# A change to a kernel

A Trainium2 kernel in raw Bass. Each change is traced through the code before it is run; then its result is given, and at the end why.

## The inputs

From the reference program:

~~~python
D_MODEL = 1024
BATCH = 1
SEQ = 512
DEPTH = 1
DEC_BATCH = 8
DEC_SEQ = 4
PAST_LEN = 1024
PAGE_SIZE = 128
HEAD_DIM = 64
NSA_WIDTH = 3 * D_MODEL // 4
NSA_HEADS = NSA_WIDTH // HEAD_DIM
NSA_GROUPS = 2
NSA_HPG = NSA_HEADS // NSA_GROUPS
CMP_LEN = 32
CMP_STRIDE = 16
CMP_HID = 64
SLC_BLOCK = 64
N_SELECT = 16
WINDOW = 512
Q_BLOCK = 64
FORCE_SCORE = 1e4
RWKV_WIDTH = 3 * D_MODEL // 4
RWKV_HEAD_DIM = 64
RWKV_HEADS = RWKV_WIDTH // RWKV_HEAD_DIM
DECAY_LORA = 64
ICL_LORA = 64
GATE_LORA = 128
RWKV_SPLITS = (RWKV_WIDTH, RWKV_WIDTH, RWKV_WIDTH, DECAY_LORA, ICL_LORA, GATE_LORA)
RWKV_PROJ = 3 * RWKV_WIDTH + DECAY_LORA + ICL_LORA + GATE_LORA
GN_EPS = 64e-5
MEM_TOKENS = 256
MEM_HEADS = 4
MEM_WIDTH = D_MODEL // 2
MEM_HEAD_DIM = MEM_WIDTH // MEM_HEADS
N_BRANCHES = 3
D_FF = ((-(-8 * D_MODEL // 3) + 255) // 256) * 256
NSA_KV_COLS = 3 * 2 * NSA_GROUPS * HEAD_DIM
RMS_EPS = 1e-6
kernel_name = 'nsa_rwkv7_memory_hybrid_step'
~~~

The reference program's inputs, by name, type and shape:

~~~text
x_prompt: float32 [1, 512, 1024]
x_sample: float32 [8, 4, 1024]
cache_cmp_k: float32 [1, 80, 128, 2, 64]
cache_cmp_v: float32 [1, 80, 128, 2, 64]
cache_slc_k: float32 [1, 80, 128, 2, 64]
cache_slc_v: float32 [1, 80, 128, 2, 64]
cache_win_k: float32 [1, 8, 512, 2, 64]
cache_win_v: float32 [1, 8, 512, 2, 64]
state_rwkv_shift: float32 [1, 8, 2560]
state_rwkv_wkv: float32 [1, 8, 12, 64, 64]
cache_mem_k: float32 [1, 8, 256, 4, 128]
cache_mem_v: float32 [1, 8, 256, 4, 128]
page_table: int32 [8, 8]
mem_prompt: float32 [1, 256, 1024]
attn_norm: float32 [1, 1024]
w_in: float32 [1, 1024, 7716]
cmp_pe_k: float32 [1, 32, 64]
cmp_w1_k: float32 [1, 2048, 64]
cmp_b1_k: float32 [1, 64]
cmp_w2_k: float32 [1, 64, 64]
cmp_pe_v: float32 [1, 32, 64]
cmp_w1_v: float32 [1, 2048, 64]
cmp_b1_v: float32 [1, 64]
cmp_w2_v: float32 [1, 64, 64]
rwkv_mu: float32 [1, 2560]
rwkv_w0: float32 [1, 768]
rwkv_w2: float32 [1, 64, 768]
rwkv_a0: float32 [1, 768]
rwkv_a2: float32 [1, 64, 768]
rwkv_g2: float32 [1, 128, 768]
rwkv_kk: float32 [1, 768]
rwkv_ka: float32 [1, 768]
rwkv_rk: float32 [1, 12, 64]
rwkv_ln_g: float32 [1, 768]
rwkv_ln_b: float32 [1, 768]
mem_norm: float32 [1, 1024]
w_mem_kv: float32 [1, 1024, 1024]
w_o_nsa: float32 [1, 768, 1024]
w_o_rwkv: float32 [1, 768, 1024]
w_o_mem: float32 [1, 512, 1024]
w_out: float32 [1, 1024, 1024]
ffn_norm: float32 [1, 1024]
w_gate: float32 [1, 1024, 2816]
w_up: float32 [1, 1024, 2816]
w_down: float32 [1, 2816, 1024]
final_norm: float32 [1024]
~~~

## The kernel

This version passes the check below. Parts that the changes do not touch are left out, as marked.

~~~python
import numpy as np
from contextlib import ExitStack
import concourse.bass as bass
# ... lines 4 to 9 stand in the diff
P = 128
D = 1024
KT = D // P
TP, TS = 512, 32
T = TP + TS
HALF_T = T // 2
QT = TP // P
HD = 64
NG, HPG = 2, 6
NB, NQ = 8, 4
MEM_H, MEM_T = 4, 256
PAST, PAGE = 1024, 128
# ... lines 22 to 24 left out
CMP = 16
NC_P = TP // CMP - 1
NC_S = PAST // CMP - 1
PAIRS = 6
C = 64
NCH = TP // C
# ... lines 31 to 36 left out
T_Q, T_KV, T_MQ, N_IN = 0, 6, 12, 16
R_R, R_K, R_V, R_LORA, R_GD, N_RW = 0, 6, 12, 18, 19, 20
T_CK, T_CV, T_SK, T_SV, T_WK, T_WV = range(T_KV, T_KV + 6)
# ... lines 40 to 50 left out
SEG = {}
def _segments():
    at = 0
# ... lines 54 to 65 left out
        lo, hi = SEG[name]
# ... lines 67 to 122 left out
    at = np.cumsum([0, 768, 768, 36, 2560, 512, 3072])
# ... lines 124 to 147 left out
    w1 = np.stack([f(f"cmp_w1_{n}")[0].reshape(2, CMP, HD, HD).transpose(2, 1, 0, 3) for n in "kv"], 1)
# ... lines 149 to 204 left out
def bc(ap, axis, n):
    a = ap.unsqueeze(axis)
    shape = list(a.shape)
    shape[axis] = n
    return a.to_broadcast(shape)
class Steps:
    def __init__(self, engine, sem):
        self.engine, self.sem, self.base, self.n, self.it = engine, sem, 0, 0, None
    def loop(self, it, each):
        self.it, self.each, self.start = it, each, self.base + self.n
        self.base, self.n = self.start, 0
    def end(self, times):
        assert self.n == self.each, (self.n, self.each)
        self.base, self.n, self.it = self.start + times * self.each, 0, None
# ... lines 219 to 221 left out
        at = self.base + self.n
        self.engine.wait_ge(self.sem, at if self.it is None else self.it * self.each + at)
def program(nc, A):
    with ExitStack() as ctx:
        def sb(name, shape, dt=F32):
            return ctx.enter_context(nc.sbuf_tensor("sb_" + name, shape, dt))
        def sem(name):
            return ctx.enter_context(nc.semaphore(name))
        acc = [ctx.enter_context(nc.psum_tensor(f"acc{n}", [P, 2, 512], F32)) for n in range(4)]
# ... lines 231 to 235 left out
        onsaT = sb("onsaT", [P, HPG, T])
        omemT = sb("omemT", [P, MEM_H, T])
        gates_tm = sb("gates_tm", [P, QT + 1, 36])
        gates_s = sb("gates_s", [36, TS])
        stat = sb("stat", [P, 24])
        work = sb("work", [P, 35200])
        at = [0]
        def region(start, *shape):
            if start is None:
                start = at[0]
            n = int(np.prod(shape))
            at[0] = start + n
            assert at[0] <= 35200, at[0]
            ap = work[:, start:start + n]
            names = "abcd"[:len(shape)]
            if len(shape) == 1:
                return ap
            return ap.rearrange(f"p ({' '.join(names)}) -> p {' '.join(names)}",
                                **dict(zip(names[1:], shape[1:])))
        def const(name, rows=P):
            lo, hi = SEG[name]
            return cst[0:rows, lo:hi]
        def v(name, k, n=1):
            return vec[:, VEC[name] + k:VEC[name] + k + n]
        ident = const("ident")
        qT = region(0, 6, T)
        kvT = region(None, 6, T)
        mqT = region(None, 4, T)
        in_all = region(0, N_IN, T)
        att0 = at[0]
        mem_tm = region(att0 + 8 * D + KT * MEM_T, 2, D)
        w1 = region(None, 2, CMP, P)
        w1_rows = region(None, 2, 16, HD)
        pe_cols = region(None, 2, 16)
        b1 = region(None, 2)
        w2 = region(None, 2, HD)
        att1 = at[0]
        v_tm = region(att0, 2, QT + 1, P)
        mkT = region(None, MEM_H, MEM_T)
        u_sb = region(None, NG, 2, TS)
# ... lines 276 to 293 stand in the diff
        v_pages = region(None, 4, NPG, P)
# ... lines 295 to 320 left out
        zT = region(None, PAIRS, T)
        R_BT = at[0]
# ... lines 323 to 333 left out
        gd_sig = region(32800, T)
        lw_g = region(None, 6 * P)
        fill_now = region(None, 2, T)
# ... lines 337 to 343 stand in the diff
        memT = region(None, KT, MEM_T)
        mem_rows = region(None, 2, D)
        assert at[0] <= scan0 + 16 * T
# ... lines 347 to 352 left out
        XX = region(None, 2, 2, 2 * 3 * C).rearrange("p q s (x k c) -> p q s x k c", x=2, c=C)
# ... lines 354 to 359 left out
        S = region(None, PAIRS, C)
        wT_s = region(None, PAIRS, TS)
        assert at[0] <= 32800
        S_s = region(R_V * T, NB, PAIRS, C)
        S_out = region(R_K * T, PAIRS, NB, C)
# ... lines 365 to 376 left out
        consts_in, x_in = sem("consts_in"), [sem("x_in"), sem("mem_x_in")]
        w_in_slot = [sem(f"w_in_slot{n}") for n in range(RING)]
# ... lines 379 to 385 stand in the diff
        rw_in, rw_evicted, mixed = map(sem, ("rw_in", "rw_evicted", "mixed"))
        lo_act, lo_mm, lo_out, kn_sq, kn_mm, kn_max, kn_inv, ex_in, ex_out, bo_in, bo_mm, bo_out, prep_done = map(
            sem, ("lo_act", "lo_mm", "lo_out", "kn_sq", "kn_mm", "kn_max", "kn_inv", "ex_in", "ex_out",
                  "bo_in", "bo_mm", "bo_out", "prep_done"))
        staged, tb_mm, tv_mm, bk_rows, v_rows, gram_mm, gram_out, xt_made, x_mm, x_out, y_mm, y_out = map(
            sem, ("staged", "tb_mm", "tv_mm", "bk_rows", "v_rows", "gram_mm", "gram_out", "xt_made", "x_mm", "x_out",
                  "y_mm", "y_out"))
        w_mm, w_out, u_mm, u_out, u_out_odd, o_mm, s_mm, s_out, yt_out, s_zero = map(
            sem, ("w_mm", "w_out", "u_mm", "u_out", "u_out_odd", "o_mm", "s_mm", "s_out", "yt_out", "s_zero"))
        fill_mm, fill_out = sem("fill_mm"), sem("fill_out")
# ... lines 396 to 403 stand in the diff
            sem, ("mg_sig", "mg_mm", "mg_part", "xT_in", "x1_added", "sqT_made", "sqT_summed", "rms_inv",
                  "hf_done", "gu_act", "ff_done", "dn_mm"))
        ids_in = spread_in = sem("ids_in")
        k_in, v_in = [sem("k_in0"), sem("k_in1")], sem("v_in")
        (su_mm, su_done, sp_mm, sp_done, sk_mm, sk_done, sv_done, ss_a, ss_b, ss_act, ss_dve, sq_done, sg_mm, sg_done) = map(
            sem, ("su_mm", "su_done", "sp_mm", "sp_done", "sk_mm", "sk_done", "sv_done", "ss_a", "ss_b", "ss_act",
                  "ss_dve", "sq_done", "sg_mm", "sg_done"))
        sx_max, sx_exp, si_in, si_mm, st_mm, st_dve, st_act, so_mm, so_done, sf_mm, sf_done = map(
            sem, ("sx_max", "sx_exp", "si_in", "si_mm", "st_mm", "st_dve", "st_act", "so_mm", "so_done", "sf_mm",
# ... lines 413 to 426 stand in the diff
        ms_s, ms_max, ms_exp, ms_turn, ms_copied, ms_pv, ms_done = (
            cs_mm, cs_shift, cs_exp, cs_turn, cs_copied, cs_out, cs_o)
        MA, MS = NG * QT, NG * QT + QT
        n_stored = [0]
        N_FILL = N_IN + 3 * KT
        PLAN, PLANNED = {}, [0]
        def plan(key, steps):
            PLAN[key] = (PLANNED[0], PLANNED[0] + steps)
            PLANNED[0] += steps
        def filled(key):
# ... lines 437 to 453 stand in the diff
        assert PLANNED[0] == 2 * KT * N_FILL
# ... lines 455 to 465 left out
        block = ctx.enter_context(nc.Block())
# ... lines 467 to 473 stand in the diff
                if wait is not None:
                    sp.wait_ge(slot_used, wait)
                sp.dma_start(ring[:, s, :], A["w_stream"][n]).then_inc(w_in_slot[s], 16)
# ... lines 477 to 549 left out
        def _(pool):
# ... lines 551 to 588 left out
            pool.wait_ge(staged, NCH + 1)
# ... lines 590 to 609 stand in the diff
            pool.wait_ge(mem_stored, 16)
            pool.dma_start(mem_tm, A["mem_kv"].rearrange("(n p) d -> p n d", p=P)).then_inc(mem_back, 16)
# ... lines 612 to 634 left out
        def _(pe):
# ... lines 636 to 640 left out
            def settle():
                pe.sem_inc(pe_passed, 1)
# ... lines 643 to 679 left out
            def tokens(a, lhsT, rhs):
                for b in range(2):
                    mm = pe.matmul(acc[a][:, b, 0:HALF_T], lhsT, rhs[:, b * HALF_T:(b + 1) * HALF_T], start=True, stop=True)
                return mm
            fill_w = [None]
            def fill(key):
                for at_ in range(*PLAN.get(key, (0, 0))):
                    f, step = divmod(at_, 2 * KT)
                    half, k = divmod(step, KT)
                    if step == 0:
                        fill_w[0] = weights(S_IN + f)
                    if k == 0 and f:
                        pe.wait_ge(fill_out, 2 * f + half - 1)
                    mm = pe.matmul(acc[3][:, half, 0:HALF_T], fill_w[0][:, k, :], hT[:, k, half * HALF_T:(half + 1) * HALF_T],
                                   start=k == 0, stop=k == KT - 1)
                    if step == KT - 1:
                        mm.then_inc(fill_mm, 1)
                    elif step == 2 * KT - 1:
                        mm.then_inc(slot_used, 1)
# ... lines 699 to 715 left out
            for i in range(PAIRS):
# ... lines 717 to 719 left out
                    pe.wait_ge(bo_out, i)
# ... lines 721 to 726 stand in the diff
                return slice(0, n), slice(n, 2 * n)
# ... lines 728 to 877 left out
            fill((NCH, 9))
            pe.wait_ge(u_out, NCH + 1)
            pe.wait_ge(u_out_odd, NCH + 1)
# ... lines 881 to 910 stand in the diff
                for t in range(QT + 1):
                    rows = P if t < QT else TS
                    mm = pe.transpose(acc[n][0:rows, t // QT, t % QT * P:t % QT * P + P],
# ... lines 914 to 920 stand in the diff
                                   start=n == 0, stop=n == 15)
            mm.then_inc(cp_mm, 1)
            for kind, tile in enumerate((T_CK, T_CV)):
# ... lines 924 to 953 left out
            for u, (g, t) in enumerate(CMP_UNITS):
# ... lines 955 to 968 left out
                for r in range(HPG):
                    mm = pe.transpose(o[:, r, :], c_prob[:, r, :], ident)
                mm.then_inc(cs_turn, 1)
                fill(("cmp", u, 1))
# ... lines 973 to 1059 stand in the diff
            o = acc[0][:].rearrange("p a (n t) -> p (a n) t", t=TS)
            for n in range(3 * HPG):
# ... lines 1062 to 1259 left out
        def _(act):
# ... lines 1261 to 1263 left out
            for i in range(2):
                act.dma_start(x_tm[:, 5 + i, :], A["mem_x"][i * P:(i + 1) * P]).then_inc(x_in[1], 16)
            own = Steps(act, act_own)
            act.wait_ge(means, 1)
            for i, (rows, *_) in enumerate(NORM):
# ... lines 1269 to 1275 stand in the diff
            act.activation(gates_s[:], acc[2][0:36, 1, 0:TS], ACT.Sigmoid).then_inc(gates_done, 1)
            act.wait_ge(slot_used, S_RW)
# ... lines 1278 to 1280 left out
            h2 = lambda a: a.rearrange("p (b t) -> p b t", b=2)
# ... lines 1282 to 1286 left out
            def evict(key):
                for h in range(*(x // KT for x in PLAN.get(key, (0, 0)))):
                    f, half = h // 2, h % 2
                    if half:
                        act.wait_ge(slot_used, S_IN + f + 1)
                    else:
                        act.wait_ge(fill_mm, f + 1)
                        if f >= 2:
                            act.wait_ge(spilled[f % 2], f // 2 * 16)
                    scale = HD ** -0.5 if f < T_KV else P ** -0.5 if T_MQ <= f < N_IN else 1.0
                    act.activation(fill_now[:, f % 2, half * HALF_T:(half + 1) * HALF_T], acc[3][:, half, 0:HALF_T],
                                   ACT.Copy, scale=scale).then_inc(fill_out, 1)
# ... lines 1299 to 1314 left out
            for i in range(PAIRS):
                ins = act.activation(k_norm[:, i, :], k_norm[:, i, :], ACT.Ln)
# ... lines 1317 to 1330 stand in the diff
            def x_copy(c, n, l, first, last):
                act.wait_ge(x_mm, solved(c) + l + 1)
                for x in range(first, last):
                    ins = act.activation(XX[0:2 * n, c % 2, :, x, :, 0:n],
# ... lines 1335 to 1382 left out
            evict((NCH, 10))
            def gn_square(i):
# ... lines 1385 to 1402 stand in the diff
                act.activation(hid[0:HD, kind, :, 0:NC_P],
                               acc[3][0:HD, 0, kind * 2 * TS:(kind + 1) * 2 * TS].rearrange("p (g n) -> p g n", g=NG)[:, :, 0:NC_P],
                               ACT.Gelu_apprx_tanh, bias=pre_bias[0:HD, kind:kind + 1]).then_inc(cp_done, 1)
            for u, (g, t) in enumerate(CMP_UNITS):
                act.wait_ge(cs_shift, u + 1)
                act.activation(c_prob, c_shift, ACT.Exp).then_inc(cs_exp, 1)
# ... lines 1409 to 1468 stand in the diff
                    n, rows = half * 4 + b, slice(b * 32, (b + 1) * 32)
                    act.wait_ge(ss_a, n + 1)
                    for g in range(NG):
                        ins = act.activation(scores[rows, g, S0:S0 + PAST], acc[g][rows].rearrange("p a c -> p (a c)"),
# ... lines 1473 to 1475 left out
                    for kind in range(2):
                        ins = act.activation(hid_s[0:HD, kind, :, 0:NC_S],
# ... lines 1478 to 1531 left out
        def _(dve):
            own = Steps(dve, dve_own)
            own(dve.memset(stat[:], 1.0))
            dve.memset(stat[:, 20:21], RMS_EPS)
            dve.memset(stat[:, 21:22], GN_EPS).then_inc(means, 1)
# ... lines 1537 to 1543 stand in the diff
            for i, (rows, t0, dst, gain) in enumerate(NORM):
                dve.wait_ge(turned, i + 1)
# ... lines 1546 to 1548 left out
            h2 = lambda a: a.rearrange("p (b t) -> p b t", b=2)
# ... lines 1550 to 1659 left out
            def uv_split(i):
                if i >= 2:
                    dve.wait_ge(uvb_used, i - 1)
                for e in range(2):
# ... lines 1664 to 1695 stand in the diff
                ins = dve.tensor_copy(v_tm[0:TS, n, QT, :], acc[n][0:TS, 1, 0:P])
            ins.then_inc(rows_done, 2)
            dve.wait_ge(cp_mm, 1)
            dve.wait_ge(cmp_in, 96)
# ... lines 1700 to 1709 left out
            for u, (g, t) in enumerate(CMP_UNITS):
# ... lines 1711 to 1720 left out
                own(dve.tensor_tensor(c_prob, c_prob, bc(const("cmp01")[:, t * NC_P:(t + 1) * NC_P], 1, HPG), ALU.mult))
                dve.tensor_tensor(c_prob, c_prob, bc(small[:, 16:16 + HPG], 2, NC_P), ALU.mult).then_inc(cs_prob, 1)
# ... lines 1723 to 1790 stand in the diff
            dve.memset(q_half, 0.0)
            own(dve.memset(imp, 0.0))
            with dve.Fori(0, 2) as half:
                own.loop(half, 15)
                dve.wait_ge(ss_b, half * 4)
                for g in range(NG):
                    gs = slice(g * HD, (g + 1) * HD)
                    ins = dve.tensor_copy(q_half[gs, g, :, 0:HPG * NQ].rearrange("p b (r q) -> p b r q", q=NQ),
# ... lines 1799 to 1945 left out
~~~

## The check

Each version is built for the chip and then run in the instruction-level simulator with its race detector on. The run must end, and the outputs must be finite and agree with the reference within bounds. A version can fail by a data race, a semaphore race, a deadlock, NaN or inf, wrong values, a read of memory that it has not written, or a refusal by the build. The simulator fills memory that was never written with NaN and refuses most reads of bytes that still belong to an earlier tile. The race detector takes semaphore waits and drains, with what follows from them, as order. Queue order serves between TensorE's matmuls and transposes, except in the row-tile case below; on another engine it does not order a compute instruction's write after an earlier compute instruction's read, whatever the distance. It also counts as data races, when nothing orders them, two engines on one PSUM bank and 32-partition quadrant, reads included; two matmuls from different row tiles of one tiling mode into one bank and quadrant; and two Pool instructions in which different Q7 cores both read or both write the same 16 partitions, the cores being counted from each operand's start partition. A wait on an engine's compute instruction covers its earlier compute instructions. Most reads of SBUF or PSUM bytes last written under another tensor's name are refused, padding included.

## Change 1, to the kernel above

~~~diff
--- before.py
+++ after.py
@@ -4,6 +4,7 @@
 from concourse import mybir
 F32 = mybir.dt.float32
 I32 = mybir.dt.int32
+BF16 = mybir.dt.bfloat16
 ALU = mybir.AluOpType
 ACT = mybir.ActivationFunctionType
 AX = mybir.AxisListType.X
@@ -276,18 +277,18 @@
         hid = region(None, 2, NG, TS)
         kcT = region(None, TS)
         vc = region(None, P)
-        q_now = region(None, TP)
         c_shift = region(None, HPG, NC_P)
         c_prob = region(None, HPG, NC_P)
         c_probT = region(None, HPG, P)
-        q_pad = [q_now, c_probT.rearrange("p a c -> p (a c)")[:, 0:TP]]
-        o_tm = region(None, QT, HPG, P)
+        bf_ident = region(None, P // 2).bitcast(BF16)
+        bf_causal = region(None, P // 2).bitcast(BF16)
+        m_probT = [region(None, MEM_H * 2, P) for _ in range(2)]
         assert at[0] <= att0 + 8 * D
-        probs = region(att1, 2, 2, TP)
-        probsT = region(att1 + 4 * TP, 2, TP)
+        probs = region(att1, 3, 2, TP)
+        probsT = region(None, 2, 2, TP)
         m_prob = region(None, MEM_H, MEM_T)
-        m_probs = [m_prob, probs.rearrange("p a b c -> p (a b c)")[:, 0:MEM_H * MEM_T].rearrange("p (h t) -> p h t", h=MEM_H)]
-        m_probT = region(None, MEM_H * 2, P)
+        m_probs = [m_prob, region(None, MEM_H, MEM_T)]
+        assert at[0] <= 34656
         small = sb("small", [P, 96])
         pre_bias = small[:, 94:96]
         k_pages = region(att0 + 2 * (QT + 1) * P, 2, NPG, 3, P)
@@ -337,7 +338,7 @@
         lo_in = tmp[0:HD, 8, :]
         cums, e_up, e_dn, ka_a, rk_r = (tmp[:, 2 * n:2 * n + 2, :] for n in range(5))
         k_sq, k_norm = tmp[:, 0:2, :], bonusT
-        gnT = region(R_BT, 6, T)
+        gn_inverse, gn_sqr = onsaT, omemT
         pend = const("pend").rearrange("p (a c) -> p a c", a=PAIRS)
         x_tm = region(R_BT, 7, D)
         junk = region(None, D)
@@ -379,7 +380,7 @@
         slot_used = sem("slot_used")
         dve_own, act_own, pool_own = sem("dve_own"), sem("act_own"), sem("pool_own")
         pe_passed = sem("pe_passed")
-        means, roots, scaled, turned, hT_ready = map(sem, ("means", "roots", "scaled", "turned", "hT_ready"))
+        means, scaled, turned, hT_ready = map(sem, ("means", "scaled", "turned", "hT_ready"))
         gates_mm, gates_done = sem("gates_mm"), sem("gates_done")
         mem_done = sem("mem_done")
         stored = sem("stored")
@@ -396,8 +397,9 @@
         states_in, ws_mm, ws_out, wi_mm, uvb_done, uvb_used, wkv_done = map(
             sem, ("states_in", "ws_mm", "ws_out", "wi_mm", "uvb_done", "uvb_used", "wkv_done"))
         wkv_stored = sem("wkv_stored")
-        gn_mean, gn_diff, gn_sq, gn_var, gn_inv, gn_g, gn_bonus, gn_done = map(
-            sem, ("gn_mean", "gn_diff", "gn_sq", "gn_var", "gn_inv", "gn_g", "gn_bonus", "gn_done"))
+        gn_mean, gn_diff, gn_sq, gn_var, gn_log, gn_inv, gn_g, gn_bonus, gn_done = map(
+            sem, ("gn_mean", "gn_diff", "gn_sq", "gn_var", "gn_log", "gn_inv", "gn_g", "gn_bonus", "gn_done"))
+        wkv_sum = sem("wkv_sum")
         y_stored, y_back, in_back, mem_back = map(sem, ("y_stored", "y_back", "in_back", "mem_back"))
         spilled, sig_in = [sem("spilled0"), sem("spilled1")], [sem("sig_in0"), sem("sig_in1")]
         mg_sig, mg_mm, mg_part, xT_in, x1_added, sqT_made, sqT_summed, rms_inv, hf_done, gu_act, ff_done, dn_mm = map(
@@ -413,14 +415,13 @@
                   "sf_done"))
         K_IN, V_IN = 4 * 16 * (NPG + 1), NB * 16 * (NPG + 1)
         ms_q, ms_norm, ms_ft = sem("ms_q"), sem("ms_norm"), sem("ms_ft")
-        cmp_in = sem("cmp_in")
+        cmp_in, bf_done = sem("cmp_in"), sem("bf_done")
         rows_mm, rows_done = sem("rows_mm"), sem("rows_done")
         cp_mm, cp_done = sem("cp_mm"), sem("cp_done")
         cs_mm, cs_shift, cs_exp, cs_prob, cs_turn, cs_copied, cs_out, cs_o = map(
             sem, ("cs_mm", "cs_shift", "cs_exp", "cs_prob", "cs_turn", "cs_copied", "cs_out", "cs_o"))
-        at_q, at_s, at_max, at_exp, at_turn, at_cs, at_cw, at_pv, at_o = map(
-            sem, ("at_q", "at_s", "at_max", "at_exp", "at_turn", "at_cs", "at_cw", "at_pv", "at_o"))
-        ot_mm, ot_done = sem("ot_mm"), sem("ot_done")
+        at_s, at_max, at_exp, at_scaled, at_turn, at_copied, at_pv, at_o = map(
+            sem, ("at_s", "at_max", "at_exp", "at_scaled", "at_turn", "at_copied", "at_pv", "at_o"))
         ma_s, ma_max, ma_exp, ma_prob, ma_turn, ma_copied, ma_pv, ma_done = (
             cs_mm, cs_shift, cs_exp, cs_prob, cs_turn, cs_copied, cs_out, cs_o)
         mk_in, mv_in = k_in, v_in
@@ -437,17 +438,21 @@
             assert PLAN[key][1] % (2 * KT) == 0
             return PLAN[key][1] // (2 * KT)
         for i in range(PAIRS):
-            plan(("lo", i), 14)
-            plan(("kn", i), 14)
+            plan(("lo", i), 6)
+            plan(("kn", i), 6)
         for i in range(PAIRS):
-            plan(("ex", i), 16 if i else 8)
+            plan(("ex", i), 28 if i else 34)
+        plan(("ex", PAIRS), 10)
+        assert PLANNED[0] == 2 * KT * N_IN
         for c in range(NCH):
             for r, n in {0: 1, 2: 2, 3: 3, 4: 2, 5: 1, 6: 2, 7: 1, 8: 2, 9: 1, 10: 2, 11: 1, 12: 2, 13: 1, 14: 1}.items():
                 plan((c, r), n)
         for r, n in {0: 2, 2: 2, 3: 4, 4: 2, 6: 4, 7: 4, 8: 4, 9: 4, 10: 6}.items():
             plan((NCH, r), n)
         for i in range(PAIRS):
-            plan(("gn", i), 8)
+            plan(("gn", i), 4)
+        for i in range(PAIRS):
+            plan(("gf", i), 4)
         for u in range(8):
             plan(("cmp", u, 0), 8)
             plan(("cmp", u, 1), 8)
@@ -467,7 +472,8 @@
         QUARTERS = ((0, 0), (1, 1), (0, 1), (1, 0))
         NPC = PAGE // CMP
         CMP_UNITS = [(g, t) for g in range(NG) for t in range(QT)]
-        ATT_UNITS = [(g, t) for t in range(QT) for g in range(NG)]
+        ATT_UNITS = [(r, t, b) for r in range(HPG) for t in range(QT) for b in range(2)]
+        N_ATT = len(ATT_UNITS)
         @block.sync
         def _(sp):
             def load(n, s, wait=None):
@@ -590,20 +596,23 @@
             pool.dma_start(S_s, A["state_in"]).then_inc(states_in, 16)
             pool.wait_ge(s_out, NCH)
             pool.dma_start(A["wkv_p"], S).then_inc(wkv_stored, 16)
+            for i in range(PAIRS):
+                pool.wait_ge(wkv_sum, i + 1)
+                pool.tensor_tensor(S_out[:, i], S_out[:, i], bc(pend[:, i, NCH:], 2, C), ALU.mult).then_inc(wkv_done, 1)
             pool.wait_ge(wkv_done, PAIRS)
             pool.dma_start(A["wkv_s"], S_out).then_inc(wkv_stored, 16)
+            for g in range(2):
+                pool.dma_start(w1[g * HD:(g + 1) * HD].rearrange("p a c h -> p a (c h)"), A["cmp_w1"]).then_inc(cmp_in, 16)
+            pool.dma_start(w1_rows, A["cmp_w1_rows"]).then_inc(cmp_in, 16)
+            pool.dma_start(pe_cols, A["cmp_pe"]).then_inc(cmp_in, 16)
+            pool.dma_start(b1[0:HD], A["cmp_b1"]).then_inc(cmp_in, 16)
+            pool.dma_start(w2[0:HD], A["cmp_w2"]).then_inc(cmp_in, 16)
             pool.wait_ge(wkv_stored, 32)
             for n in range(2):
                 pool.wait_ge(spilled[n], 16 * N_IN // 2)
             pool.dma_start(kvT, A["kvT"].rearrange("n p t -> p n t")).then_inc(in_back, 16)
             pool.dma_start(qT, qm_out[:, 0:6]).then_inc(in_back, 16)
             pool.dma_start(mqT, qm_out[:, 6:10]).then_inc(in_back, 16)
-            for g in range(2):
-                pool.dma_start(w1[g * HD:(g + 1) * HD].rearrange("p a c h -> p a (c h)"), A["cmp_w1"]).then_inc(cmp_in, 16)
-            pool.dma_start(w1_rows, A["cmp_w1_rows"]).then_inc(cmp_in, 16)
-            pool.dma_start(pe_cols, A["cmp_pe"]).then_inc(cmp_in, 16)
-            pool.dma_start(b1[0:HD], A["cmp_b1"]).then_inc(cmp_in, 16)
-            pool.dma_start(w2[0:HD], A["cmp_w2"]).then_inc(cmp_in, 16)
             for i in range(PAIRS):
                 pool.wait_ge(gn_done, i + 1)
                 pool.dma_start(rwkv_out[:, i], zT[:, i, :]).then_inc(y_stored, 16)
@@ -721,6 +730,7 @@
                 else:
                     pe.wait_ge(kn_max, PAIRS)
                 tokens(2, const("headsum"), rk_r[:, i % 2, :]).then_inc(bo_mm, 1)
+            fill(("ex", PAIRS))
             both = lambda n: acc[n][:].rearrange("p a c -> p (a c)")
             feats = (slice(0, HD), slice(HD, P))
             def heads(n):
@@ -881,30 +891,36 @@
             settle()
             out_y(NCH, TS)
             fill((NCH, 10))
-            for i in range(PAIRS):
+            pe.wait_ge(yt_out, NCH + 1)
+            tokens(0, const("headsum"), zT[:, 0, :]).then_inc(gn_mean, 1)
+            def new_states(i):
                 pe.wait_ge(uvb_done, i + 1)
                 if i >= 2:
-                    pe.wait_ge(wkv_done, i - 1)
+                    pe.wait_ge(wkv_sum, i - 1)
                 settle()
                 for e in range(2):
                     mm = pe.matmul(acc[1][feats[e], i % 2, :], bk_tm[0:2 * TS, par, i, e * HD:(e + 1) * HD],
                                    uv_b[0:2 * TS, i % 2, e].rearrange("p b c -> p (b c)"), start=True, stop=True)
                 mm.then_inc(uvb_used, 1)
-            pe.wait_ge(yt_out, NCH + 1)
-            pe.wait_ge(wkv_done, PAIRS)
-            tokens(0, const("headsum"), zT[:, 0, :]).then_inc(gn_mean, 1)
+            new_states(0)
+            new_states(1)
             for i in range(PAIRS):
-                if i:
-                    pe.wait_ge(gn_done, i)
-                tokens(2, lw_g[:, i * P:(i + 1) * P], gd_sig).then_inc(gn_g, 1)
-                pe.wait_ge(gn_diff, i + 1)
                 if i < PAIRS - 1:
+                    pe.wait_ge(gn_diff, i + 1)
                     tokens(0, const("headsum"), zT[:, i + 1, :]).then_inc(gn_mean, 1)
                 pe.wait_ge(gn_sq, i + 1)
                 if i:
-                    pe.wait_ge(gn_inv, i)
-                tokens(1, const("headsum"), gnT[:, 2 + i % 2, :]).then_inc(gn_var, 1)
+                    pe.wait_ge(gn_log, i)
+                tokens(2, const("headsum"), gn_sqr[:, i % 2, :]).then_inc(gn_var, 1)
+                if i + 2 < PAIRS:
+                    new_states(i + 2)
                 fill(("gn", i))
+            pe.wait_ge(wkv_sum, PAIRS)
+            for i in range(PAIRS):
+                if i >= 2:
+                    pe.wait_ge(gn_done, i - 1)
+                tokens(i % 2, lw_g[:, i * P:(i + 1) * P], gd_sig).then_inc(gn_g, 1)
+                fill(("gf", i))
             pe.wait_ge(gn_done, PAIRS)
             pe.wait_ge(in_back, 48)
             for n, tile in enumerate((T_SV, T_WV)):
@@ -914,7 +930,7 @@
                                       in_all[:, tile, t * P:t * P + rows], ident)
             mm.then_inc(rows_mm, 1)
             pe.wait_ge(cmp_in, 96)
-            pe.wait_ge(fill_out, 2 * filled(("gn", PAIRS - 1)))
+            pe.wait_ge(fill_out, 2 * filled(("gf", PAIRS - 1)))
             for kind in range(2):
                 for n in range(16):
                     mm = pe.matmul(acc[3][0:HD, 1, kind:kind + 1], w1_rows[:, kind, n, :], pe_cols[:, kind, n:n + 1],
@@ -973,87 +989,83 @@
                 pe.wait_ge(cs_copied, u + 1)
                 if u >= 1:
                     pe.wait_ge(cs_o, u)
-                for r in range(HPG):
-                    mm = pe.matmul(acc[2][:, 0, r * HD:(r + 1) * HD], c_probT[0:NC_P, r, :], vc[0:NC_P, gs],
-                                   start=True, stop=True)
+                for x in range(2):
+                    mm = pe.matmul(acc[2][gs, x, 0:3 * P], vc[0:NC_P, gs],
+                                   c_probT[0:NC_P, 3 * x:3 * x + 3, :].rearrange("p r t -> p (r t)"), start=True, stop=True)
                 mm.then_inc(cs_out, 1)
-            def att_scores(it, u):
-                g, t = ATT_UNITS[u]
+            def att_scores(u):
+                r, t, b = ATT_UNITS[u]
                 w = (t + 1) * P
-                pe.wait_ge(at_exp, it * 8 + u + 1)
-                for b, tile in enumerate((T_SK, T_WK)):
-                    o = acc[u % 2][:, b, :]
-                    pe.matmul(o[:, 0:w], q_pad[g][:, t * P:(t + 1) * P], in_all[:, tile, 0:w], start=True, stop=False)
-                    mm = pe.matmul(o[:, t * P:w], ident, const("causal"), start=False, stop=True)
+                if u >= 2:
+                    pe.wait_ge(at_exp, u - 1)
+                settle()
+                for g in range(NG):
+                    gs = slice(g * HD, (g + 1) * HD)
+                    pe.matmul(acc[u % 2][:, g, 0:w], qT[gs, r, t * P:w], in_all[gs, (T_SK, T_WK)[b], 0:w],
+                              start=True, stop=False)
+                for g in range(NG):
+                    mm = pe.matmul(acc[u % 2][:, g, t * P:w], bf_ident, bf_causal, start=False, stop=True)
                 mm.then_inc(at_s, 1)
-            def att_turn(it, u):
-                g, t = ATT_UNITS[u]
-                pe.wait_ge(at_exp, it * 8 + u + 3)
-                pe.wait_ge(at_cs, it * 8 + u + 1)
-                pe.wait_ge(at_cw, it * 8 + u + 1)
-                for b in range(2):
+            def att_turn(u):
+                r, t, b = ATT_UNITS[u]
+                pe.wait_ge(at_scaled, u + 1)
+                if u:
+                    pe.wait_ge(at_copied, u)
+                for g in range(NG):
                     for k in range(t + 1):
-                        mm = pe.transpose(acc[2][:, b, k * P:(k + 1) * P], probs[:, u % 2, b, k * P:(k + 1) * P], ident)
+                        mm = pe.transpose(acc[2][:, g, k * P:(k + 1) * P], probs[:, u % 3, g, k * P:(k + 1) * P], ident)
                 mm.then_inc(at_turn, 1)
-            def att_values(it, u):
-                g, t = ATT_UNITS[u]
-                pe.wait_ge(at_cs, it * 8 + u + 2)
-                pe.wait_ge(at_cw, it * 8 + u + 2)
-                pe.wait_ge(at_o, it * 8 + u + 1)
-                for b in range(2):
-                    for k in range(t + 1):
-                        mm = pe.matmul(acc[3][:, u % 2, b * HD:(b + 1) * HD], probsT[:, b, k * P:(k + 1) * P],
-                                       v_tm[:, b, k, g * HD:(g + 1) * HD], start=k == 0, stop=k == t)
+            def att_values(u):
+                r, t, b = ATT_UNITS[u]
+                pe.wait_ge(at_copied, u + 1)
+                if t == 0 and b == 0 and r >= 2:
+                    pe.wait_ge(at_o, r - 1)
+                settle()
+                for k in range(t + 1):
+                    for g in range(NG):
+                        mm = pe.matmul(acc[3][g * HD:(g + 1) * HD, r % 2, t * P:(t + 1) * P],
+                                       v_tm[:, b, k, g * HD:(g + 1) * HD], probsT[:, u % 2, g, k * P:(k + 1) * P],
+                                       start=b == 0 and k == 0, stop=b == 1 and k == t, skip_group_check=True)
                 mm.then_inc(at_pv, 1)
             pe.wait_ge(cs_o, len(CMP_UNITS))
             pe.wait_ge(fill_out, 2 * N_FILL)
-            pe.wait_ge(at_o, 2)
-            with pe.Fori(0, HPG) as it:
-                pe.wait_ge(at_q, it + 1)
-                for u in range(8):
-                    att_scores(it, u)
-                    if u >= 2:
-                        att_values(it, u - 2)
-                    if u >= 1:
-                        att_turn(it, u - 1)
-                att_values(it, 6)
-                att_turn(it, 7)
-                att_values(it, 7)
-            for r in range(HPG):
-                if r == 0:
-                    pe.wait_ge(at_o, 2 + 8 * HPG)
-                else:
-                    pe.wait_ge(ot_done, r)
-                for t in range(QT):
-                    mm = pe.transpose(acc[0][:, r % 2, t * P:(t + 1) * P], o_tm[:, t, r, :], ident)
-                mm.then_inc(ot_mm, 1)
-            pe.wait_ge(ot_done, HPG)
+            pe.wait_ge(bf_done, 1)
+            for u in range(N_ATT + 3):
+                if u < N_ATT:
+                    att_scores(u)
+                if 2 <= u < N_ATT + 2:
+                    att_turn(u - 2)
+                if u >= 3:
+                    att_values(u - 3)
             def memory_scores(t):
                 if t >= 2:
                     pe.wait_ge(ma_exp, MA + t - 1)
                 for h in range(MEM_H):
-                    mm = pe.matmul(acc[3 * (t % 2)][:, h // 2, h % 2 * MEM_T:(h % 2 + 1) * MEM_T],
+                    mm = pe.matmul(acc[t % 2][:, h // 2, h % 2 * MEM_T:(h % 2 + 1) * MEM_T],
                                    mqT[:, h, t * P:(t + 1) * P], mkT[:, h, :], start=True, stop=True)
                 mm.then_inc(ma_s, 1)
             memory_scores(0)
+            memory_scores(1)
             for t in range(QT):
-                if t < QT - 1:
-                    memory_scores(t + 1)
                 pe.wait_ge(ma_prob, MA + t + 1)
                 if t >= 1:
                     pe.wait_ge(ma_copied, MA + t)
                 for h in range(MEM_H):
                     for n in range(2):
-                        mm = pe.transpose(acc[1][:, h // 2, (h % 2 * 2 + n) * P:(h % 2 * 2 + n + 1) * P],
+                        mm = pe.transpose(acc[2][:, h // 2, (h % 2 * 2 + n) * P:(h % 2 * 2 + n + 1) * P],
                                           m_probs[t % 2][:, h, n * P:(n + 1) * P], ident)
                 mm.then_inc(ma_turn, 1)
+                if t < QT - 2:
+                    memory_scores(t + 2)
                 pe.wait_ge(ma_copied, MA + t + 1)
-                if t >= 1:
-                    pe.wait_ge(ma_done, MA + t)
+                if t >= 2:
+                    pe.wait_ge(ma_done, MA + t - 1)
+                else:
+                    pe.wait_ge(at_o, HPG - 1 + t)
                 for h in range(MEM_H):
                     for n in range(2):
-                        mm = pe.matmul(acc[2][:, 0, h * P:(h + 1) * P], mem_tm[:, n, TP + h * P:TP + (h + 1) * P],
-                                       m_probT[:, h * 2 + n, :], start=n == 0, stop=n == 1)
+                        mm = pe.matmul(acc[3][:, t % 2, h * P:(h + 1) * P], mem_tm[:, n, TP + h * P:TP + (h + 1) * P],
+                                       m_probT[t % 2][:, h * 2 + n, :], start=n == 0, stop=n == 1)
                 mm.then_inc(ma_pv, 1)
             pe.wait_ge(spread_in, 32)
             pe.wait_ge(ma_done, MA + QT)
@@ -1269,7 +1281,7 @@
                 act.wait_ge(x_in[i > QT], 32 if i > QT else 16 * (QT + 1))
                 own(act.activation(junk[0:rows], x_tm[0:rows, i, :], ACT.Square, accum_out=stat[0:rows, i:i + 1]))
             own(act.activation(stat[:, 8:15], stat[:, 0:7], ACT.Ln, scale=1.0 / D, bias=stat[:, 20:21]))
-            act.activation(stat[:, 8:15], stat[:, 8:15], ACT.Exp, scale=-0.5).then_inc(roots, 1)
+            act.activation(stat[:, 8:15], stat[:, 8:15], ACT.Exp, scale=-0.5).then_inc(means, 1)
             act.wait_ge(gates_mm, 1)
             act.activation(gates_tm[:, 0:QT, :], acc[2][:, 0, 0:36 * QT].rearrange("p (n c) -> p n c", n=QT),
                            ACT.Sigmoid).then_inc(gates_done, 1)
@@ -1317,14 +1329,19 @@
             own(ins)
             for i in range(PAIRS):
                 act.activation(k_norm[:, i, :], k_norm[:, i, :], ACT.Exp, scale=-0.5).then_inc(kn_inv, 1)
-            for i in range(PAIRS):
-                evict(("ex", i))
+            def exponentials(i):
                 if i >= 2:
                     act.wait_ge(prep_done, i - 1)
                 act.activation(ka_a[:, i % 2, :], bT[:, i, :], ACT.Identity, scale=v("ka", i), bias=ka1[:, i:i + 1])
                 act.wait_ge(ex_in, i + 1)
                 act.activation(e_up[:, i % 2, :], cums[:, i % 2, :], ACT.Exp, scale=-DECAY)
                 act.activation(e_dn[:, i % 2, :], cums[:, i % 2, :], ACT.Exp, scale=DECAY).then_inc(ex_out, 1)
+            exponentials(0)
+            for i in range(PAIRS):
+                if i < PAIRS - 1:
+                    exponentials(i + 1)
+                evict(("ex", i))
+            evict(("ex", PAIRS))
             both = lambda n: acc[n][:].rearrange("p a c -> p (a c)")
             flat = lambda a: a.rearrange("p a c -> p (a c)")
             halves = lambda a, w: a[:, :, 0:3 * w].rearrange("p s (k c) -> p s k c", c=w)
@@ -1385,18 +1402,20 @@
                 act.wait_ge(gn_diff, i + 1)
                 if i >= 2:
                     act.wait_ge(gn_var, i - 1)
-                act.activation(gnT[:, 2 + i % 2, :], gnT[:, i % 2, :], ACT.Square, scale=HD ** -0.5).then_inc(gn_sq, 1)
+                act.activation(gn_sqr[:, i % 2, :], zT[:, i, :], ACT.Square, scale=HD ** -0.5).then_inc(gn_sq, 1)
             gn_square(0)
             for i in range(PAIRS):
                 act.activation(bonusT[:, i, :], bonusT[:, i, :], ACT.Identity, bias=v("lnb", i)).then_inc(gn_bonus, 1)
-                act.wait_ge(gn_var, i + 1)
-                if i:
-                    act.wait_ge(gn_done, i)
-                own(act.activation(h2(gnT[:, 4, :]), acc[1][:, :, 0:HALF_T], ACT.Ln, bias=stat[:, 21:22]))
-                act.activation(gnT[:, 5, :], gnT[:, 4, :], ACT.Exp, scale=-0.5).then_inc(gn_inv, 1)
                 if i < PAIRS - 1:
                     gn_square(i + 1)
+                act.wait_ge(gn_var, i + 1)
+                act.activation(h2(gn_inverse[:, i, :]), acc[2][:, :, 0:HALF_T], ACT.Ln, bias=stat[:, 21:22]).then_inc(gn_log, 1)
                 evict(("gn", i))
+            act.wait_ge(gn_log, PAIRS)
+            for i in range(PAIRS):
+                act.activation(gn_inverse[:, i, :], gn_inverse[:, i, :], ACT.Exp, scale=-0.5).then_inc(gn_inv, 1)
+            for i in range(PAIRS):
+                evict(("gf", i))
             act.wait_ge(cp_mm, 3)
             act.wait_ge(cp_done, 2)
             for kind in range(2):
@@ -1409,60 +1428,53 @@
                 evict(("cmp", u, 0))
                 evict(("cmp", u, 1))
                 act.wait_ge(cs_out, u + 1)
-                act.activation(o_tm[:, t, :, g * HD:(g + 1) * HD],
-                               acc[2][:, 0, 0:HPG * HD].rearrange("p (r d) -> p r d", r=HPG), ACT.Copy)\
+                act.activation(onsaT[g * HD:(g + 1) * HD, :, t * P:(t + 1) * P].rearrange("p (x r) t -> p x r t", x=2),
+                               acc[2][g * HD:(g + 1) * HD, :, 0:3 * P].rearrange("p x (r t) -> p x r t", r=3), ACT.Copy)\
                    .then_inc(cs_o, 1)
             act.wait_ge(cs_out, len(CMP_UNITS))
-            act.sem_inc(at_exp, 2)
-            act.sem_inc(at_cw, 1)
-            def att_exp(it, u):
-                g, t = ATT_UNITS[u]
-                w = (t + 1) * P
-                act.wait_ge(at_max, it * 8 + u + 1)
-                act.wait_ge(at_turn, it * 8 + u - 1) if u >= 2 else None
-                if u < 2:
-                    act.wait_ge(at_turn, it * 8)
-                for b in range(2):
-                    ins = act.activation(probs[:, u % 2, b, 0:w], acc[u % 2][:, b, 0:w], ACT.Exp,
-                                         bias=small[:, 2 * (u % 2) + b:2 * (u % 2) + b + 1],
-                                         accum_out=small[:, 8 + 2 * (u % 2) + b:9 + 2 * (u % 2) + b])
+            def att_exp(u):
+                r, t, b = ATT_UNITS[u]
+                w, c = (t + 1) * P, 8 * (u % 4)
+                act.wait_ge(at_max, u + 1)
+                if u >= 3:
+                    act.wait_ge(at_turn, u - 2)
+                for g in range(NG):
+                    ins = act.activation(probs[:, u % 3, g, 0:w], acc[u % 2][:, g, 0:w], ACT.Exp,
+                                         bias=small[:, c + g:c + g + 1], accum_out=small[:, c + 2 + g:c + 3 + g])
                 ins.then_inc(at_exp, 1)
-            def att_copy(it, u):
-                g, t = ATT_UNITS[u]
-                w = (t + 1) * P
-                act.wait_ge(at_turn, it * 8 + u + 1)
-                act.wait_ge(at_pv, it * 8 + u)
-                act.activation(probsT[:, 1, 0:w], acc[2][:, 1, 0:w], ACT.Copy).then_inc(at_cw, 1)
-            with act.Fori(0, HPG) as it:
-                act.wait_ge(at_s, it * 8)
-                for g in range(NG):
-                    gs = slice(g * HD, (g + 1) * HD)
-                    ins = act.activation(q_pad[g][gs], qT[gs, bass.ds(it, 1), 0:TP].rearrange("p a t -> p (a t)"), ACT.Copy)
-                ins.then_inc(at_q, 1)
-                for u in range(8):
-                    att_exp(it, u)
-                    if u >= 1:
-                        att_copy(it, u - 1)
-                att_copy(it, 7)
-            for r in range(HPG):
-                act.wait_ge(ot_mm, r + 1)
-                act.activation(onsaT[:, r, 0:TP], acc[0][:, r % 2, :], ACT.Copy).then_inc(ot_done, 1)
+            def att_copy(u):
+                r, t, b = ATT_UNITS[u]
+                act.wait_ge(at_turn, u + 1)
+                if u >= 2:
+                    act.wait_ge(at_pv, u - 1)
+                act.activation(probsT[:, u % 2, :, 0:(t + 1) * P], acc[2][:, :, 0:(t + 1) * P], ACT.Copy).then_inc(at_copied, 1)
+            for u in range(N_ATT + 2):
+                if u < N_ATT:
+                    att_exp(u)
+                if u >= 2:
+                    att_copy(u - 2)
             def memory_exp(t):
                 act.wait_ge(ma_max, MA + t + 1)
                 if t >= 2:
                     act.wait_ge(ma_turn, MA + t - 1)
-                d = 24 + 12 * (t % 2)
+                d = 32 + 12 * (t % 2)
                 for h in range(MEM_H):
                     ins = act.activation(m_probs[t % 2][:, h, :],
-                                         acc[3 * (t % 2)][:, h // 2, h % 2 * MEM_T:(h % 2 + 1) * MEM_T], ACT.Exp,
+                                         acc[t % 2][:, h // 2, h % 2 * MEM_T:(h % 2 + 1) * MEM_T], ACT.Exp,
                                          bias=small[:, d + h:d + h + 1], accum_out=small[:, d + 4 + h:d + 5 + h])
                 ins.then_inc(ma_exp, 1)
             memory_exp(0)
+            memory_exp(1)
             for t in range(QT):
-                if t < QT - 1:
-                    memory_exp(t + 1)
+                act.wait_ge(ma_turn, MA + t + 1)
+                if t >= 2:
+                    act.wait_ge(ma_pv, MA + t - 1)
+                act.activation(m_probT[t % 2][:].rearrange("p a c -> p (a c)"), acc[2][:].rearrange("p a c -> p (a c)"), ACT.Copy)\
+                   .then_inc(ma_copied, 1)
+                if t < QT - 2:
+                    memory_exp(t + 2)
                 act.wait_ge(ma_pv, MA + t + 1)
-                act.activation(omemT[:, :, t * P:(t + 1) * P], acc[2][:, 0, :].rearrange("p (h t) -> p h t", h=MEM_H),
+                act.activation(omemT[:, :, t * P:(t + 1) * P], acc[3][:, t % 2, :].rearrange("p (h t) -> p h t", h=MEM_H),
                                ACT.Copy).then_inc(ma_done, 1)
             with act.Fori(0, 2) as half:
                 for b in range(4):
@@ -1537,7 +1549,7 @@
             dve.wait_ge(consts_in, 48)
             dve.tensor_scalar(mu1, v("mu", 0, N_RW), -1.0, 1.0, ALU.mult, ALU.add).then_inc(means, 1)
             dve.tensor_scalar(ka1, v("ka", 0, PAIRS), -1.0, 1.0, ALU.mult, ALU.add).then_inc(means, 1)
-            dve.wait_ge(roots, 1)
+            dve.wait_ge(means, 4)
             for i, (rows, *_) in enumerate(NORM):
                 dve.tensor_scalar(x_tm[0:rows, i, :], x_tm[0:rows, i, :], stat[0:rows, 8 + i:9 + i], None, ALU.mult)\
                    .then_inc(scaled, 1)
@@ -1664,32 +1676,30 @@
                     ins = dve.tensor_tensor(uv_b[0:2 * TS, i % 2, e], bc(uv[0:2 * TS, NCH % 2, i, e, :], 1, NB),
                                             bc(const("umask", 2 * TS), 2, C), ALU.mult)
                 ins.then_inc(uvb_done, 1)
-            uv_split(0)
-            for i in range(PAIRS):
-                if i < PAIRS - 1:
-                    uv_split(i + 1)
-                dve.wait_ge(uvb_used, i + 1)
-                own(dve.tensor_tensor(S_out[:, i], acc[1][:, i % 2, :].rearrange("p (b c) -> p b c", b=NB),
-                                      S_s[:, :, i, :], ALU.add))
-                dve.tensor_tensor(S_out[:, i], S_out[:, i], bc(pend[:, i, NCH:], 2, C), ALU.mult).then_inc(wkv_done, 1)
             def gn_difference(i):
                 dve.wait_ge(gn_mean, i + 1)
-                if i >= 2:
-                    dve.wait_ge(gn_sq, i - 1)
-                dve.scalar_tensor_tensor(h2(gnT[:, i % 2, :]), acc[0][:, :, 0:HALF_T], -1.0 / HD, h2(zT[:, i, :]),
+                dve.scalar_tensor_tensor(h2(zT[:, i, :]), acc[0][:, :, 0:HALF_T], -1.0 / HD, h2(zT[:, i, :]),
                                          ALU.mult, ALU.add).then_inc(gn_diff, 1)
+            uv_split(0)
+            uv_split(1)
             gn_difference(0)
             for i in range(PAIRS):
-                y, d = zT[:, i, :], gnT[:, i % 2, :]
+                dve.wait_ge(uvb_used, i + 1)
+                dve.tensor_tensor(S_out[:, i], acc[1][:, i % 2, :].rearrange("p (b c) -> p b c", b=NB),
+                                  S_s[:, :, i, :], ALU.add).then_inc(wkv_sum, 1)
+                if i + 2 < PAIRS:
+                    uv_split(i + 2)
                 if i < PAIRS - 1:
                     gn_difference(i + 1)
+            dve.wait_ge(gn_diff, PAIRS)
+            for i in range(PAIRS):
+                y = zT[:, i, :]
                 dve.wait_ge(gn_inv, i + 1)
-                dve.wait_ge(gn_diff, i + 1)
-                own(dve.tensor_tensor(y, d, gnT[:, 5, :], ALU.mult))
+                own(dve.tensor_tensor(y, y, gn_inverse[:, i, :], ALU.mult))
                 dve.wait_ge(gn_bonus, i + 1)
                 own(dve.scalar_tensor_tensor(y, y, v("lng", i), bonusT[:, i, :], ALU.mult, ALU.add))
                 dve.wait_ge(gn_g, i + 1)
-                dve.tensor_tensor(h2(y), h2(y), acc[2][:, :, 0:HALF_T], ALU.mult).then_inc(gn_done, 1)
+                dve.tensor_tensor(h2(y), h2(y), acc[i % 2][:, :, 0:HALF_T], ALU.mult).then_inc(gn_done, 1)
             dve.wait_ge(rows_mm, 1)
             for n in range(2):
                 dve.tensor_copy(v_tm[:, n, 0:QT, :].rearrange("p t c -> p (t c)"), acc[n][:, 0, :])
@@ -1723,68 +1733,52 @@
                 dve.wait_ge(cs_turn, u + 1)
                 dve.tensor_copy(c_probT[0:NC_P], acc[1][0:NC_P].rearrange("p a (r t) -> p (a r) t", t=P)[:, 0:HPG, :])\
                    .then_inc(cs_copied, 1)
+            dve.tensor_copy(bf_ident, ident)
+            dve.tensor_copy(bf_causal, const("causal")).then_inc(bf_done, 1)
             dve.wait_ge(cs_o, len(CMP_UNITS))
-            dve.sem_inc(at_cs, 1)
-            own(dve.memset(q_pad[0][HD:P], 0.0))
-            own(dve.memset(q_pad[1][0:HD], 0.0))
-            dve.sem_inc(at_o, 2)
-            def att_max(it, u):
-                g, t = ATT_UNITS[u]
-                w = (t + 1) * P
-                dve.wait_ge(at_s, it * 8 + u + 1)
-                dve.tensor_reduce(small[:, 2 * (u % 2):2 * (u % 2) + 2], acc[u % 2][:, :, 0:w], AX, ALU.max, negate=True)\
+            def att_max(u):
+                r, t, b = ATT_UNITS[u]
+                c = 8 * (u % 4)
+                dve.wait_ge(at_s, u + 1)
+                dve.tensor_reduce(small[:, c:c + 2], acc[u % 2][:, :, 0:(t + 1) * P], AX, ALU.max, negate=True)\
                    .then_inc(at_max, 1)
-            def att_copy(it, u):
-                g, t = ATT_UNITS[u]
-                w = (t + 1) * P
-                d = 8 + 2 * (u % 2)
-                dve.wait_ge(at_turn, it * 8 + u + 1)
-                dve.wait_ge(at_pv, it * 8 + u)
-                dve.tensor_copy(probsT[:, 0, 0:w], acc[2][:, 0, 0:w]).then_inc(at_cs, 1)
-                dve.wait_ge(at_o, it * 8 + u + 1)
-                own(dve.reciprocal(small[:, d + 4:d + 6], small[:, d:d + 2]))
-                gate = gates_tm[:, t, g * 18:g * 18 + 18].rearrange("p (r b) -> p r b", b=3)[:, bass.ds(it, 1), 1:3]
-                own(dve.tensor_tensor(small[:, d + 4:d + 6], small[:, d + 4:d + 6], gate.rearrange("p a b -> p (a b)"),
-                                      ALU.mult))
-            def att_out(it, u):
-                g, t = ATT_UNITS[u]
-                d = 8 + 2 * (u % 2)
-                o = o_tm[:, t, bass.ds(it, 1), g * HD:(g + 1) * HD].rearrange("p a d -> p (a d)")
-                dve.wait_ge(at_pv, it * 8 + u + 1)
-                own(dve.scalar_tensor_tensor(o, acc[3][:, u % 2, 0:HD], small[:, d + 4:d + 5], o, ALU.mult, ALU.add))
-                dve.scalar_tensor_tensor(o, acc[3][:, u % 2, HD:2 * HD], small[:, d + 5:d + 6], o, ALU.mult, ALU.add)\
-                   .then_inc(at_o, 1)
-            with dve.Fori(0, HPG) as it:
-                own.loop(it, 8 * 3)
-                for u in range(8):
-                    att_max(it, u)
-                    if u >= 1:
-                        att_copy(it, u - 1)
-                    if u >= 2:
-                        att_out(it, u - 2)
-                att_out(it, 6)
-                att_copy(it, 7)
-                att_out(it, 7)
-            own.end(HPG)
+            def att_scale(u):
+                r, t, b = ATT_UNITS[u]
+                w, c = (t + 1) * P, 8 * (u % 4)
+                dve.wait_ge(at_exp, u + 1)
+                own(dve.reciprocal(small[:, c + 4:c + 6], small[:, c + 2:c + 4]))
+                own(dve.tensor_tensor(small[:, c + 6:c + 8], small[:, c + 4:c + 6],
+                                      gates_tm[:, t, r * 3 + 1 + b:36:18], ALU.mult))
+                for g in range(NG):
+                    ins = dve.tensor_scalar(probs[:, u % 3, g, 0:w], probs[:, u % 3, g, 0:w],
+                                            small[:, c + 6 + g:c + 7 + g], None, ALU.mult)
+                ins.then_inc(at_scaled, 1)
+            def att_out(r):
+                dve.wait_ge(at_pv, 2 * QT * (r + 1))
+                dve.tensor_tensor(onsaT[:, r, 0:TP], acc[3][:, r % 2, :], onsaT[:, r, 0:TP], ALU.add).then_inc(at_o, 1)
+            for u in range(N_ATT + 1):
+                if u < N_ATT:
+                    att_max(u)
+                if u >= 1:
+                    att_scale(u - 1)
+                if u >= 5 and (u - 5) % (2 * QT) == 2 * QT - 1:
+                    att_out((u - 5) // (2 * QT))
             def memory_max(t):
-                d = 24 + 12 * (t % 2)
+                d = 32 + 12 * (t % 2)
                 dve.wait_ge(ma_s, MA + t + 1)
-                dve.tensor_reduce(small[:, d:d + 4], acc[3 * (t % 2)][:].rearrange("p a (h t) -> p (a h) t", h=2), AX,
+                dve.tensor_reduce(small[:, d:d + 4], acc[t % 2][:].rearrange("p a (h t) -> p (a h) t", h=2), AX,
                                   ALU.max, negate=True).then_inc(ma_max, 1)
             memory_max(0)
+            att_out(HPG - 1)
+            memory_max(1)
             for t in range(QT):
-                if t < QT - 1:
-                    memory_max(t + 1)
-                d = 24 + 12 * (t % 2)
+                d = 32 + 12 * (t % 2)
                 dve.wait_ge(ma_exp, MA + t + 1)
                 own(dve.reciprocal(small[:, d + 8:d + 12], small[:, d + 4:d + 8]))
                 dve.tensor_tensor(m_probs[t % 2], m_probs[t % 2], bc(small[:, d + 8:d + 12], 2, MEM_T), ALU.mult)\
                    .then_inc(ma_prob, 1)
-                dve.wait_ge(ma_turn, MA + t + 1)
-                if t >= 1:
-                    dve.wait_ge(ma_pv, MA + t)
-                dve.tensor_copy(m_probT[:].rearrange("p a c -> p (a c)"), acc[1][:].rearrange("p a c -> p (a c)"))\
-                   .then_inc(ma_copied, 1)
+                if t < QT - 2:
+                    memory_max(t + 2)
             dve.wait_ge(sg_mm, 1)
             dve.tensor_copy(grep[:].rearrange("p a c -> p (a c)"), acc[0][:].rearrange("p a c -> p (a c)")[:, 0:18 * TS])\
                .then_inc(sg_done, 1)
~~~

### Trace

1. The hunks, in order.
- `BF16` added.
- Regions: `q_now`, `q_pad`, `o_tm` go; `bf_ident`, `bf_causal` and two `m_probT` come; `probs` gets 3 slots, `probsT` 2.
- `gnT` is replaced by `onsaT` and `omemT`.
- Semaphores: `roots`, `ot_*`, `at_q/cs/cw` go; `gn_log`, `wkv_sum`, `bf_done`, `at_scaled`, `at_copied` come.
- The fill plan is redistributed.
- `ATT_UNITS` becomes 48 units (r, t, b).
- Pool takes the `pend` multiply; the `w1`..`w2` DMAs move ahead of `wait_ge(wkv_stored, 32)`.
- PE: states and group norm interleaved (`acc[0..2]`); cmp values written transposed; attention unrolled; memory attention rebanked.
- ACT and DVE: matching rewrites; `means` replaces `roots`.

2. Plan. KT = 8. lo/kn: 6·12 = 72; ex: 34 + 5·28 = 174; plus 10 gives 256 = 2·8·16, so the new assert holds. The old sum was 168 + 88 = 256, and gn+gf is 24 + 24 = 48 as before. `filled(("gf",5))` ends where the old gn ended. `evict` floors by KT over contiguous ranges, so every half is evicted once. With ex0 = 72..106, ACT runs `exponentials(1)` before `evict(("ex",0))`, which needs only `ex_in`; `exponentials(2)` needs `prep_done` 1. The PE and DVE lines of this phase are partly left out.

3. `means`. DVE increments three times (memset, `mu1`, `ka1`), ACT once, and DVE waits for 4, which needs all of them. ACT's `wait_ge(means, 1)` precedes ACT's own increment, so DVE's memset meets it. Could a wait at 2 or 3 be met by ACT's increment instead of DVE's? No such wait stands in the printed lines. ACT reads `ka1` in `exponentials`, and how that read is ordered lies in the omitted lines 1278 to 1314. ACT's increment is not ordered against DVE's second and third increments, so values 2 and 3 are ambiguous; the deciding lines are left out.

4. Space. `in_all` = 16·544 = 8704 = att0. `mem_tm` starts at 8704 + 8192 + 2048 = 18944 and ends at 20992. `w1` 20992–25088, `w1_rows` –27136, `pe_cols` –27168, `b1` –27170, `w2` –27298 = att1. `probs` 3072, `probsT` 2048, two `m_prob` 2048: 34466 ≤ 34656. First group: removed 512 + 3072, added 128 + 2048, so that assert loosens. `fill_now` begins at 32800 + 544 + 768 = 34112 and overlaps the second `m_probs` (33442–34466). The first writer of that, `memory_exp(1)`, runs on ACT long after the last evict. The spill DMA reading `fill_now` is left out.

5. Moved `cmp_in` DMAs. They write 20992–27298 after `wait_ge(wkv_done, PAIRS)` only. Do live tensors lie there? `S_s` starts at 12·544 = 6528 with 3072 elements, and `S_out` at 3264; both are below 9600. `S` and `wT_s` end at or below 32800. `S` is read by the `wkv_p` DMA, whose wait now comes after these writes; `zT`, `bonusT`, `XX`, `bk_tm` and `S` have addresses that are left out. The old position followed `wkv_stored` 32 and the `spilled` waits but no `gn_done`, so the norm tensors were already live there. The new exposure is `S`. `wkv_done` 6 follows `wkv_sum` 6, hence `uvb_used` 6, so scan reads of `bk_tm` and `uv_b` are finished.

6. Pool multiply. All operands are SBUF, which GpSimd may use. Six instructions touch partitions 0–127 starting at 0, so each core keeps its own 16 partitions, and the columns are disjoint. `wkv_sum` i+1 orders each one, and the store waits `wkv_done` 6.

7. States and norm. `new_states(i)` writes `acc[1]` bank i%2 after `wkv_sum` i−1, DVE's read of that bank. `tokens(0)` for i+1 waits `gn_diff` i+1. `tokens(2)` waits `gn_log` i. For i = 0 the earlier reader of `acc[2]` is in omitted lines, as it was for the old gate matmul, now preceded by `yt_out` and `gn_sq` 1. Cycle check: PE i=0 needs `gn_diff` 1 (DVE, before its loop), `gn_sq` 1, then `uvb_done` 3 (DVE i=0, after `uvb_used` 1); all arrive. `gn_sqr` slot reuse waits `gn_var` i−1. Gate matmul i=0 overwrites `acc[0]`, last read by difference 5; PE waited `gn_sq` 6, which followed `gn_diff` 6. `acc[1]` is covered by `wkv_sum` 6. DVE overwrites `zT[:, i]` after `gn_inv`, an ACT increment later than the squares. Evicts of gf come after the `gn_inv` increments, so PE's gf fills cannot block `gn_done`.

8. Cmp output. `acc[2][gs, x, 0:384]` has M = 64 and K = 31, in banks 0 and 1, after `cs_o` u. ACT overwrites `onsaT`, last read as `gn_inverse` before `gn_done` 6, which PE waited. Both g and all t fill columns 0:512.

9. Scores. g=0 uses rows 0–63 into bank 0, g=1 rows 64–127 into bank 1: different row tiles, different banks. The mask matmuls use the full array, another tiling mode. Unit u−2 wrote the same banks, ordered by `at_exp` u−1. u=0 and u=1 overwrite `acc[0]` and `acc[1]` after `cs_o` 8 and `bf_done`, which follows DVE's last `cs_copied` read. DVE's max precedes ACT's exp through `at_max`, so the two never share the bank. `bf_*` are written by DVE under `work` before `bf_done`.

10. Slots. `probs` u%3 waits `at_turn` u−2, the turn of u−3. `acc[2]` waits `at_copied` u. `probsT` waits `at_pv` u−1. For `small` slot u%4: `att_max(u)` rewrites the bias after `at_s` u+1, which follows exp u−2. ACT's `accum_out` overwrites the sum read by scale u−4, and `at_max` u+1 is later on DVE. Gate slice: r=5, b=1 gives 17, 35, two columns. Order: DVE u=12 needs `at_pv` 8, issued in PE trip 10, before scores 12. No cycle forms.

11. Values accumulate. Bank r%2, quadrants of g. For t=1: b=0, k=0 has start, which clears the bank's bits for those quadrants and sets columns 128:256; k=1 adds, and b=1 adds. t=0's columns are already complete, and the Trainium skill, PSUM — Partial Sum Buffer, says only bits are cleared, not data. Both groups are never open on one quadrant. Reuse at r≥2 waits `at_o` r−1.

12. Memory attention. `memory_scores(0/1)` overwrite `acc[0/1]`; PE waited `at_scaled` 48, after exp 47. The first transpose into `acc[2]` follows `at_copied` 48. t=0 writes `acc[3]` bank 0 after `at_o` 5; t=1 after `at_o` 6. DVE's `att_out(5)` reads bank 1 while ACT reads bank 0. `small` 32–56 is clear of slots 0–32; `memory_max(t+2)` follows DVE's `ma_exp` wait. `m_prob` (32418–) and `omemT` were last used long before.

13. Weighing. No fault follows from the printed lines. The open places are `means` (step 3), the earlier `cmp_in` DMAs (step 5) and `fill_now` (step 4). The riskiest printed access is the `acc[3]` bank reuse, closed by `pe.wait_ge(at_o, r - 1)` and `pe.wait_ge(at_o, HPG - 1 + t)`. The forecast is a pass; a semaphore race on `means` ranks next.

Verdict before the run: it passes the check (chance of passing: 60 in 100).

### Result

The version failed with a data race.

~~~text
RaceCondition: Single-core race (core 0)
WRITE(sb_work) without proper synchronization with prior op READ(sb_work) that updates spilled0 to 320, but this WRITE only waited on spilled0 >= 304. The prior op is SDMA packets on HWDGE queue of SP (qSPDynamicHW) engines 0,1,2,3,4,5,6,7,8,9,10,11,12,13,14,15 (#110 on engine 0).
Prior Instruction I-280 :  SP DMACopy wait:S[fill_out]>=78 out=[dt.float32@branch_gates_set+1462816:[[1632, 128], [1, 544]]] in=[dt.float32@sb_work_set+34112:[[35200, 128], [1, 544]]] queue=qSPDynamicHW mode=Copy oob_is_err=True cce_op=AluOpType.bypass single_packet=False ant_dge_precooked=True  update:S[spilled0]+=16
Current Instruction I-9871 : ACT Activation out=[dt.float32@sb_work_set+33954:[[35200, 128], [1, 256]], dt.float32@sb_small_set+50:[[96, 128], [1, 1]]] in=[dt.float32@acc1_set+512:[[1024, 128], [1, 256]], dt.float32@sb_small_set+46:[[96, 128], [1, 1]], 1, 0] func=ActivationFunctionType.Exp 
~~~

## Trying a fix

The earlier operation is SP's spill DMA I-280, which reads columns 34112 to 34656, slot 0 of `fill_now`, and raises `spilled0` to 320. The write is ACT's I-9871, `memory_exp(1)` for head 2. The change gives `m_probs[1]` its own region, `region(None, MEM_H, MEM_T)`, at 33442 to 34466, so head 2 covers 33954 to 34210 and head 3 follows. With `N_FILL` = 40 the last even fill is 38: `evict` waits for `spilled[0]` at 19 · 16 = 304 and then fills the slot. Nothing on ACT waits for the DMA that then reads it, and an ACT instruction's place in program order does not order a DMA. Step 4 noted the overlap but weighed only the evict. A repair by a wait on `spilled[0]` needs the full count, 320, before the first write there. The wait keeps the new buffer; slot 1, from 34656, is untouched.

~~~diff
--- before.py
+++ after.py
@@ -1465,4 +1465,5 @@
                 ins.then_inc(ma_exp, 1)
             memory_exp(0)
+            act.wait_ge(spilled[0], N_FILL // 2 * 16)
             memory_exp(1)
             for t in range(QT):
~~~

The wait for 320 counts all 20 even spills, so heads 2 and 3 are ordered after the last read of slot 0; DVE and PE follow through `ma_exp` and `ma_prob`. The message shows the DMA reaching 320 on `fill_out` alone, so no deadlock is expected, and no space total changes. `m_prob` ends at 33442, below `fill_now`. The remaining risk is a second fault after this point, in memory attention or in the left-out decode lines. Chance of passing: 84 in 100.

The patched version passed the check.

The run confirms that one wait at `N_FILL // 2 * 16`, 320, before `memory_exp(1)` closes the race and that nothing hidden behind it fails; no run was made on a chip. The patch cures the fault and adds little order beyond it: only slot 0 of `fill_now` overlaps, though heads 0 and 1 of `memory_exp(1)`, which end at 33954, wait too. It keeps the separate buffer and gives up only that `memory_exp(1)` may start before the last even spill has landed. The printed lines show no other place to mend.

## Why change 1 failed

The rule comes from the message: an engine's write after a DMA's read must be ordered after that DMA has completed, as by a wait for its full count, of its own or through another engine's wait. The Trainium skill, DMA: Bandwidth & Descriptors, likewise names the completion semaphore as the order a kernel author has.

Before the change `m_probs[1]` lay on `probs` at `att1`, and that group ended at 32418, clear of `fill_now`. The new `assert at[0] <= 34656` only keeps the region off slot 1.

On a chip the order is equally missing, and a late spill would store probabilities in `branch_gates`. However, all 48 attention units lie between the two accesses, so harm depends on timing (not run).

The trace in hindsight. Step 4 computed the overlap correctly and then set it aside: "The first writer of that, `memory_exp(1)`, runs on ACT long after the last evict." It named the spill DMA but went no further because its line is left out, and it let distance from the last evict stand in for order. The evict only writes the slot, and the DMA that reads it starts afterwards.

The DMA's line is left out, but `evict` prints its semaphore, and running `f // 2 * 16` up to the last even fill shows that its wait stops one transfer short. The only other printed wait, Pool's `16 * N_IN // 2`, is 128.

Step 13's "No fault follows from the printed lines" was therefore too strong, and it ranked `means` above `fill_now`. It also called the `acc[3]` bank reuse the riskiest printed access, while the access that raced was the printed write in `memory_exp(1)`. The `means` counting (step 3) and the moved `cmp_in` DMAs (step 5) also stand in the patched version, and the check reported neither. The address and plan sums recount correctly.

To carry over. When a change moves or enlarges a region so that it overlaps a staging buffer that DMAs read, compare the highest value that the writing engine has waited for on that DMA's semaphore, of its own or through another engine's wait, with its final count. A slot-reuse wait inside a loop never covers the last transfer from each slot.
